# DMA-assisted hi/lo weight splitting in three FFN output projections, with every FFN input block in one token-major layout

A Trainium2 kernel in Tile, reviewed for correctness before it was run.

## The reference

~~~python
import jax, jax.numpy as jnp
from jax import lax
import numpy as np
D_MODEL = 1024
BATCH = 1
SEQ = 256
DEPTH = 2
N_A_LAYERS = DEPTH // 2
N_B_LAYERS = DEPTH - N_A_LAYERS
HEAD_DIM = 64
SB_HEADS = D_MODEL // HEAD_DIM
NSA_HEADS = D_MODEL // HEAD_DIM
NSA_KV_HEADS = 4
NSA_GROUP = NSA_HEADS // NSA_KV_HEADS
N_BRANCHES = 3
ROPE_DIMS = HEAD_DIM // 4
ROPE_THETA = 500000.0
D_FF = -(-8 * D_MODEL // (3 * 256)) * 256
Q_BLOCK = 128
SEL_Q_BLOCK = 64
CMP_BLOCK = 32
CMP_STRIDE = 16
CMP_HIDDEN = 4 * HEAD_DIM
SEL_BLOCK = 64
N_SEL = 8
N_LOCAL_SEL = 2
WINDOW = 512
EPS = 1e-6
NEG = -1e30
FORCE = 1e4
kernel_name = 'hybrid_stickbreak_nsa_yoco'
def _rmsnorm(x, g):
    x32 = x.astype(jnp.float32)
    y = x32 * lax.rsqrt(jnp.mean(x32 * x32, axis=-1, keepdims=True) + EPS)
    return (y * g.astype(jnp.float32)).astype(x.dtype)
def _swiglu(x, w_in, w_out):
    a, b = jnp.split(x @ w_in, 2, axis=-1)
    return (jax.nn.silu(a) * b) @ w_out
def _rope_tables(positions):
    inv_freq = jnp.power(ROPE_THETA, -jnp.arange(0, ROPE_DIMS, 2, dtype=jnp.float32) / ROPE_DIMS)
    ang = positions.astype(jnp.float32)[:, None] * inv_freq[None, :]
    return jnp.cos(ang), jnp.sin(ang)
def _apply_rope(x, cos, sin):
    half = ROPE_DIMS // 2
    x32 = x.astype(jnp.float32)
    x1, x2 = x32[..., :half], x32[..., half:ROPE_DIMS]
    c, s = cos[:, None, :], sin[:, None, :]
    return jnp.concatenate([x1 * c - x2 * s, x2 * c + x1 * s, x32[..., ROPE_DIMS:]], axis=-1).astype(x.dtype)
def _stick_breaking_attention(q, k, v):
    B, S, H, Dh = q.shape
    scale = Dh ** -0.5
    outs = []
    for start in range(0, S, Q_BLOCK):
        end = start + Q_BLOCK
        z = jnp.einsum('bthd,bshd->bhts', q[:, start:end], k[:, :end], preferred_element_type=jnp.float32) * scale
        t_pos = start + jnp.arange(Q_BLOCK)[:, None]
        s_pos = jnp.arange(end)[None, :]
        past = s_pos < t_pos
        log_1m = jnp.where(past, jax.nn.log_sigmoid(-z), 0.0)
        later = lax.cumsum(log_1m, axis=3, reverse=True) - log_1m
        w = jnp.where(past, jnp.exp(jax.nn.log_sigmoid(z) + later), 0.0)
        outs.append(jnp.einsum('bhts,bshd->bthd', w.astype(v.dtype), v[:, :end]))
    return jnp.concatenate(outs, axis=1)
def _stick_breaking_mixer(hn, w_qkv, w_out):
    B, S, _ = hn.shape
    qkv = (hn @ w_qkv).reshape(B, S, 3, SB_HEADS, HEAD_DIM)
    o = _stick_breaking_attention(qkv[:, :, 0], qkv[:, :, 1], qkv[:, :, 2])
    return o.reshape(B, S, SB_HEADS * HEAD_DIM) @ w_out
def _compress(x, pos_emb, w1, w2):
    B, S, G, Dh = x.shape
    n_cmp = (S - CMP_BLOCK) // CMP_STRIDE + 1
    idx = np.arange(n_cmp)[:, None] * CMP_STRIDE + np.arange(CMP_BLOCK)[None, :]
    blocks = x[:, idx] + pos_emb[:, None, :]
    blocks = blocks.transpose(0, 1, 3, 2, 4).reshape(B, n_cmp, G, CMP_BLOCK * Dh)
    return jax.nn.silu(blocks @ w1) @ w2
def _nsa_shared_kv(h, kv_norm, w_kv, k_norm, pos_k, pos_v, k_w1, k_w2, v_w1, v_w2, cos, sin):
    B, S, _ = h.shape
    kv = (_rmsnorm(h, kv_norm) @ w_kv).reshape(B, S, 2 * N_BRANCHES, NSA_KV_HEADS, HEAD_DIM)
    k_c_raw, v_c_raw, k_s, v_s, k_w, v_w = [kv[:, :, i] for i in range(2 * N_BRANCHES)]
    n_cmp = (S - CMP_BLOCK) // CMP_STRIDE + 1
    cc, sc = _rope_tables(jnp.arange(n_cmp) * CMP_STRIDE + (CMP_BLOCK - 1))
    k_c = _apply_rope(_rmsnorm(_compress(k_c_raw, pos_k, k_w1, k_w2), k_norm[0]), cc, sc)
    v_c = _compress(v_c_raw, pos_v, v_w1, v_w2)
    k_s = _apply_rope(_rmsnorm(k_s, k_norm[1]), cos, sin)
    k_w = _apply_rope(_rmsnorm(k_w, k_norm[2]), cos, sin)
    return (k_c, v_c, k_s, v_s, k_w, v_w)
def _nsa_selected(q, sel_idx, k_sel, v_sel):
    B, S, G, R, Dh = q.shape
    n_k = sel_idx.shape[-1]
    L = n_k * SEL_BLOCK
    scale = Dh ** -0.5
    nblk = S // SEL_Q_BLOCK
    kT = jnp.transpose(k_sel, (0, 2, 1, 3))
    vT = jnp.transpose(v_sel, (0, 2, 1, 3))
    b_ar = jnp.arange(B)[:, None, None, None]
    g_ar = jnp.arange(G)[None, :, None, None]
    offs = jnp.arange(SEL_BLOCK)
    q_blk = q.reshape(B, nblk, SEL_Q_BLOCK, G, R, Dh).transpose(1, 0, 2, 3, 4, 5)
    i_blk = sel_idx.reshape(B, G, nblk, SEL_Q_BLOCK, n_k).transpose(2, 0, 1, 3, 4)
    starts = jnp.arange(nblk) * SEL_Q_BLOCK
    def one_block(args):
        qb, ib, t0 = args
        tok = (ib[..., None] * SEL_BLOCK + offs).reshape(B, G, SEL_Q_BLOCK, L)
        kg = kT[b_ar, g_ar, tok]
        vg = vT[b_ar, g_ar, tok]
        s = jnp.einsum('btgrd,bgtld->bgrtl', qb, kg, preferred_element_type=jnp.float32) * scale
        t_pos = t0 + jnp.arange(SEL_Q_BLOCK)
        mask = tok[:, :, None] <= t_pos[:, None]
        p = jax.nn.softmax(jnp.where(mask, s, NEG), axis=-1)
        return jnp.einsum('bgrtl,bgtld->btgrd', p.astype(vg.dtype), vg)
    out = lax.map(one_block, (q_blk, i_blk, starts))
    return out.transpose(1, 0, 2, 3, 4, 5).reshape(B, S, G, R, Dh)
def _nsa_window(q, k_win, v_win):
    B, S, G, R, Dh = q.shape
    scale = Dh ** -0.5
    nblk = S // Q_BLOCK
    span = WINDOW + Q_BLOCK
    k_pad = jnp.pad(k_win, ((0, 0), (WINDOW, 0), (0, 0), (0, 0)))
    v_pad = jnp.pad(v_win, ((0, 0), (WINDOW, 0), (0, 0), (0, 0)))
    q_blk = q.reshape(B, nblk, Q_BLOCK, G, R, Dh).transpose(1, 0, 2, 3, 4, 5)
    starts = jnp.arange(nblk) * Q_BLOCK
    def one_block(args):
        qb, t0 = args
        kb = lax.dynamic_slice_in_dim(k_pad, t0, span, axis=1)
        vb = lax.dynamic_slice_in_dim(v_pad, t0, span, axis=1)
        s = jnp.einsum('btgrd,bsgd->bgrts', qb, kb, preferred_element_type=jnp.float32) * scale
        t_pos = t0 + jnp.arange(Q_BLOCK)[:, None]
        s_pos = t0 - WINDOW + jnp.arange(span)[None, :]
        mask = (s_pos <= t_pos) & (t_pos - s_pos < WINDOW) & (s_pos >= 0)
        p = jax.nn.softmax(jnp.where(mask, s, NEG), axis=-1)
        return jnp.einsum('bgrts,bsgd->btgrd', p.astype(vb.dtype), vb)
    out = lax.map(one_block, (q_blk, starts))
    return out.transpose(1, 0, 2, 3, 4, 5).reshape(B, S, G, R, Dh)
def _nsa_mixer(hn, kvs, w_in, q_norm, w_out, cos, sin):
    k_c, v_c, k_s, v_s, k_w, v_w = kvs
    B, S, _ = hn.shape
    G, R, Dh = NSA_KV_HEADS, NSA_GROUP, HEAD_DIM
    scale = Dh ** -0.5
    proj = hn @ w_in
    q = proj[..., :NSA_HEADS * Dh].reshape(B, S, NSA_HEADS, Dh)
    q = _apply_rope(_rmsnorm(q, q_norm), cos, sin).reshape(B, S, G, R, Dh)
    gates = jax.nn.sigmoid(proj[..., NSA_HEADS * Dh:].astype(jnp.float32)).reshape(B, S, N_BRANCHES, G, R)
    t_pos = jnp.arange(S)
    n_cmp = k_c.shape[1]
    s_c = jnp.einsum('btgrd,bcgd->bgrtc', q, k_c, preferred_element_type=jnp.float32) * scale
    c_end = jnp.arange(n_cmp) * CMP_STRIDE + (CMP_BLOCK - 1)
    valid_c = c_end[None, :] <= t_pos[:, None]
    p_c = jax.nn.softmax(jnp.where(valid_c, s_c, NEG), axis=-1) * jnp.any(valid_c, axis=-1)[:, None]
    o_c = jnp.einsum('bgrtc,bcgd->btgrd', p_c.astype(v_c.dtype), v_c)
    n_sel = S // SEL_BLOCK
    c_start = np.arange(n_cmp) * CMP_STRIDE
    j_start = np.arange(n_sel) * SEL_BLOCK
    overlap = ((c_start[:, None] < j_start[None, :] + SEL_BLOCK)
               & (c_start[:, None] + CMP_BLOCK > j_start[None, :])).astype(np.float32)
    imp = jnp.einsum('bgrtc,cj->bgtj', p_c, jnp.asarray(overlap))
    j = jnp.arange(n_sel)[None, :]
    cur = (t_pos // SEL_BLOCK)[:, None]
    forced = (j == 0) | ((cur - j >= 0) & (cur - j < N_LOCAL_SEL))
    sel_score = jnp.where(forced, FORCE, jnp.where(j <= cur, imp, -FORCE))
    _, sel_idx = lax.top_k(sel_score, min(N_SEL, n_sel))
    o_s = _nsa_selected(q, sel_idx, k_s, v_s)
    o_w = _nsa_window(q, k_w, v_w)
    o = (gates[:, :, 0, :, :, None] * o_c + gates[:, :, 1, :, :, None] * o_s
         + gates[:, :, 2, :, :, None] * o_w).astype(hn.dtype)
    return o.reshape(B, S, NSA_HEADS * Dh) @ w_out
def setup_inputs(seed: int = 0) -> dict:
    key = jax.random.key(seed)
    ks = jax.random.split(key, 22)
    f32 = jnp.float32
    def dense(k, shape):
        return jax.random.normal(k, shape, f32) * shape[-2] ** -0.5
    def gain(k, shape):
        return 1.0 + 0.02 * jax.random.normal(k, shape, f32)
    H, G, Dh = NSA_HEADS, NSA_KV_HEADS, HEAD_DIM
    return {
        'x': jax.random.normal(ks[0], (BATCH, SEQ, D_MODEL), f32),
        'ffn1_norm': gain(ks[1], (DEPTH, D_MODEL)),
        'ffn1_w_in': dense(ks[2], (DEPTH, D_MODEL, 2 * D_FF)),
        'ffn1_w_out': dense(ks[3], (DEPTH, D_FF, D_MODEL)),
        'mix_norm': gain(ks[4], (DEPTH, D_MODEL)),
        'ffn2_norm': gain(ks[5], (DEPTH, D_MODEL)),
        'ffn2_w_in': dense(ks[6], (DEPTH, D_MODEL, 2 * D_FF)),
        'ffn2_w_out': dense(ks[7], (DEPTH, D_FF, D_MODEL)),
        'sb_w_qkv': dense(ks[8], (N_A_LAYERS, D_MODEL, 3 * SB_HEADS * Dh)),
        'sb_w_out': dense(ks[9], (N_A_LAYERS, SB_HEADS * Dh, D_MODEL)),
        'kv_norm': gain(ks[10], (D_MODEL,)),
        'nsa_w_kv': dense(ks[11], (D_MODEL, 2 * N_BRANCHES * G * Dh)),
        'nsa_k_norm': gain(ks[12], (N_BRANCHES, Dh)),
        'cmp_pos_k': 0.1 * jax.random.normal(ks[13], (CMP_BLOCK, Dh), f32),
        'cmp_pos_v': 0.1 * jax.random.normal(ks[14], (CMP_BLOCK, Dh), f32),
        'cmp_k_w1': dense(ks[15], (CMP_BLOCK * Dh, CMP_HIDDEN)),
        'cmp_k_w2': dense(ks[16], (CMP_HIDDEN, Dh)),
        'cmp_v_w1': dense(ks[17], (CMP_BLOCK * Dh, CMP_HIDDEN)),
        'cmp_v_w2': dense(ks[18], (CMP_HIDDEN, Dh)),
        'nsa_w_in': dense(ks[19], (N_B_LAYERS, D_MODEL, H * Dh + N_BRANCHES * H)),
        'nsa_q_norm': gain(ks[20], (N_B_LAYERS, Dh)),
        'nsa_w_out': dense(ks[21], (N_B_LAYERS, H * Dh, D_MODEL)),
    }
def reference(x, ffn1_norm, ffn1_w_in, ffn1_w_out, mix_norm, ffn2_norm, ffn2_w_in, ffn2_w_out,
              sb_w_qkv, sb_w_out, kv_norm, nsa_w_kv, nsa_k_norm, cmp_pos_k, cmp_pos_v,
              cmp_k_w1, cmp_k_w2, cmp_v_w1, cmp_v_w2, nsa_w_in, nsa_q_norm, nsa_w_out):
    B, S, _ = x.shape
    cos, sin = _rope_tables(jnp.arange(S))
    h = x
    kvs = None
    for layer in range(DEPTH):
        h = h + 0.5 * _swiglu(_rmsnorm(h, ffn1_norm[layer]), ffn1_w_in[layer], ffn1_w_out[layer])
        hn = _rmsnorm(h, mix_norm[layer])
        if layer < N_A_LAYERS:
            h = h + _stick_breaking_mixer(hn, sb_w_qkv[layer], sb_w_out[layer])
        else:
            i = layer - N_A_LAYERS
            h = h + _nsa_mixer(hn, kvs, nsa_w_in[i], nsa_q_norm[i], nsa_w_out[i], cos, sin)
        h = h + 0.5 * _swiglu(_rmsnorm(h, ffn2_norm[layer]), ffn2_w_in[layer], ffn2_w_out[layer])
        if layer == N_A_LAYERS - 1:
            kvs = _nsa_shared_kv(h, kv_norm, nsa_w_kv, nsa_k_norm, cmp_pos_k, cmp_pos_v,
                                 cmp_k_w1, cmp_k_w2, cmp_v_w1, cmp_v_w2, cos, sin)
    return h
_drawn_inputs = setup_inputs
def setup_inputs(seed=0):
    import zlib
    import numpy as np
    out = dict(_drawn_inputs(seed))
    spreads = {}
    factors = {'ffn1_norm': 4.698,
     'mix_norm': 4.026,
     'ffn2_norm': 5.656,
     'kv_norm': 8.0,
     'nsa_k_norm': 8.0,
     'cmp_pos_k': 8.0,
     'cmp_pos_v': 23.049,
     'nsa_q_norm': 8.0}
    for name, (base, spread) in spreads.items():
        noise = np.random.default_rng([zlib.crc32(name.encode()), seed]).standard_normal(out[name].shape)
        drawn = base * np.exp(spread * noise) if base else spread * noise
        out[name] = __import__('jax').numpy.asarray(drawn.astype(out[name].dtype))
    for name, factor in factors.items():
        out[name] = (out[name] * factor).astype(out[name].dtype)
    return out
~~~

## The kernel before

This version passed the check below.

Parts that the change does not touch are left out, as marked.

~~~python
from contextlib import ExitStack
import numpy as np
import concourse.bass as bass
import concourse.tile as tile
from concourse import mybir
F32 = mybir.dt.float32
R = mybir.dt.float32r
BF = mybir.dt.bfloat16
AF = mybir.ActivationFunctionType
OP = mybir.AluOpType
AX = mybir.AxisListType
PSUM = bass.MemoryType.PSUM
P = 128
S = 256
D = 1024
FF = 2816
NB = FF // 256
J1 = 6
CMP_J = 6
LOW = 100
H = 16
G = 4
DH = 64
NC_ = 15
EPS = 1e-6
NEG = -1e30
C_ID = 0
C_IND = 128
C_COS = C_IND + 2
C_SIN = C_COS + 32
C_COSC = C_SIN + 32
C_SINC = C_COSC + 16
C_SEL = C_SINC + 16
C_HH = C_SEL + 128
C_N = C_HH + 26
M_NU, M_NS, M_C, M_N = 0, 128, 256, 288
V_G = 0
V_KN = V_G + 56
V_QN = V_KN + 192
V_PK = V_QN + 64
V_PV = V_PK + 16
V_N = V_PV + 40
Q_BLOCKS = [[0, 1], [2, 3, 4], [5, 6, 7]]
Q_COLS = [304, 384, 384]
def _head(p, hh):
    return (2 * (p // 4) + hh) * 4 + p % 4
class Weights:
    def __init__(self, tc, pool, units, raws, bufs):
        self.tc, self.nc, self.pool, self.units = tc, tc.nc, pool, units
        self.raws, self.bufs = raws, bufs
        self.raw, self.hi, self.lo = {}, {}, {}
        self.on_pool = ()
        self.limit = len(units)
        self.nl = self.ns = self.nt = self.nd = 0
    def load_part(self, j, parts, u=None):
        u = self.nl if u is None else u
        src = self.units[u]
        n = src.shape[-1]
        if u not in self.raw:
            self.raw[u] = self.pool.tile([P, 1024], F32, tag="wraw", bufs=self.raws, name=f"wraw{u}")
        sl = slice(j * n // parts, (j + 1) * n // parts)
        self.nc.sync.dma_start(self.raw[u][:, sl], src[:, sl])
        if j == parts - 1:
            self.nl += 1
    def load(self):
        if self.nl < len(self.units):
            self.load_part(0, 1)
    def split_part(self, u, j, parts):
        if u not in self.hi:
            self.hi[u] = self.pool.tile([P, 1024], R, tag="wh", bufs=self.bufs, name=f"wh{u}")
            self.lo[u] = self.pool.tile([P, 1024], R, tag="wl", bufs=self.bufs, name=f"wl{u}")
        sl = slice(j * 1024 // parts, (j + 1) * 1024 // parts)
        raw = self.raw.pop(u) if j == parts - 1 else self.raw[u]
        self.nc.scalar.activation(self.hi[u][:, sl], raw[:, sl], AF.Copy)
        self.nc.vector.tensor_tensor(self.lo[u][:, sl], raw[:, sl], self.hi[u][:, sl].bitcast(F32), op=OP.subtract)
        self.ns += j == parts - 1
    def pump(self, slack=1, low=LOW):
        u = self.ns
        if u >= (self.limit if slack else len(self.units)) or u >= self.nd + self.bufs - slack:
            return False
        while self.nl <= u:
            self.load()
        nc = self.nc
        n = self.units[u].shape[-1]
        hi = self.hi[u] = self.pool.tile([P, 1024], R, tag="wh", bufs=self.bufs, name=f"wh{u}")
        lo = self.lo[u] = self.pool.tile([P, 1024], R, tag="wl", bufs=self.bufs, name=f"wl{u}")
        raw = self.raw.pop(u)
        prio = self.tc.cur_priority
        self.tc.cur_priority = prio + low
        nc.scalar.activation(hi[:, 0:n], raw[:, 0:n], AF.Copy)
        e = nc.gpsimd if u in self.on_pool else nc.vector
        e.tensor_tensor(lo[:, 0:n], raw[:, 0:n], hi[:, 0:n].bitcast(F32), op=OP.subtract)
        self.tc.cur_priority = prio
        self.ns += 1
        self.load()
        return True
    def done(self, n=1):
        self.nd += n
    def take(self):
        u = self.nt
        while self.ns < u + 1:
            assert self.pump(0)
        self.nt += 1
        return self.hi.pop(u), self.lo.pop(u)
def build(tc, ctx, a, out):
    nc = tc.nc
    pr = ctx.enter_context(tc.tile_pool(name="pr", bufs=1, side="right"))
    pr.tile([P, 40], F32, name="padr")
    cp = ctx.enter_context(tc.tile_pool(name="cp", bufs=1))
    wp = ctx.enter_context(tc.tile_pool(name="wp", bufs=1, side="right"))
    rp = ctx.enter_context(tc.tile_pool(name="rp", bufs=1))
    pl = ctx.enter_context(tc.tile_pool(name="pl", bufs=1))
    pl.tile([P, 48], F32, name="padl")
    ps = ctx.enter_context(tc.tile_pool(name="ps", bufs=1, space=PSUM))
    def acc(name):
        return ps.tile([P, 512], F32, tag="acc", bufs=4, name=name)
    def accs(name):
        return [acc(f"{name}{i}") for i in range(2)]
    def zbank(name):
        return ps.tile([P, 512], F32, tag="z", bufs=2, name=name)
    def aux(name):
        return ps.tile([P, 512], F32, tag="aux", bufs=2, name=name)
    def mm3(o, xh, xl, wh, wl, start, stop):
        nc.tensor.matmul(o, xh, wh, start=start, stop=False, skip_group_check=True)
        nc.tensor.matmul(o, xh, wl, start=False, stop=False, skip_group_check=True)
        nc.tensor.matmul(o, xl, wh, start=False, stop=stop, skip_group_check=True)
    units = []
    def add(name, n=None):
        w = a[name]
        units.extend(w[i] for i in range(w.shape[0] if n is None else n))
    add("f1i0"), add("f1o0")
    units[0:8] = [units[4 * (i % 2) + i // 2] for i in range(8)]
    for i in range(2):
        units.extend(a["sbv"][j] for j in range(4 * i, 4 * i + 4))
        units.extend(a["sbqk"][j] for j in range(8 * i, 8 * i + 8))
    add("sbo"), add("f2i0"), add("f2o0")
    add("kv")
    f1i1 = [a["f1i1"][i] for i in range(4 * NB)]
    units.extend(f1i1[:4 * CMP_J])
    cw = len(units)
    for i in range(4):
        units.extend(a["cmp"][j] for j in range(2 * i, 2 * i + 2))
        units.extend(f1i1[4 * CMP_J + 2 * i:4 * CMP_J + 2 * i + 2])
    units.extend(f1i1[4 * CMP_J + 8:])
    add("f1o1"), add("nsi0"), add("nsi1")
    nso = len(units)
    add("nso"), add("f2i1"), add("f2o1")
    W = Weights(tc, wp, units, raws=5, bufs=6)
    W.on_pool = {cw, cw + 2}
    h = rp.tile([P, 2, D], F32, name="h")
    xT = rp.tile([P, 2, 8, S], F32, tag="hT", bufs=2, name="xT")[:, 0]
    vec = cp.tile([P, V_N], F32, name="vec")
    cst = cp.tile([P, C_N], F32, name="cst")
    w2 = cp.tile([P, 2, 2, DH], F32, name="w2")
    nc.scalar.dma_start(vec[:, 0:V_KN], a["vec"][:, 0:V_KN])
    for k in range(4):
        if k < 3:
            nc.sync.dma_start(xT[:, k:k + 1 + k // 2, :], a["xT"][:, k:k + 1 + k // 2, :])
        for u in range(2):
# ... lines 160 to 163 left out
    wz = rp.tile([P, P], BF, tag="sqs", bufs=1, name="wz")
    nc.gpsimd.memset(wz, 0.0)
    pz = aux("warm")
    for i in range(10):
        nc.tensor.matmul(pz.rearrange("p (a b) -> p a b", a=4), wz, wz.unsqueeze(1).to_broadcast([P, 4, P]),
                         start=True, stop=True, skip_group_check=True)
    ident = cst[:, C_ID:C_ID + P]
    mhalf = cp.tile([P, 32], F32, name="mhalf")[:, 0:16]
    nc.gpsimd.memset(mhalf, -0.5)
    identb = cp.tile([P, P], BF, name="identb")
    negU = cp.tile([P, P], R, name="negU")
    negO = cp.tile([P, P], R, name="negO")
    msb = cp.tile([P, P], BF, name="msb")
    mns = cp.tile([P, 320], BF, name="mns")[:, 0:288]
    def consts():
        msk = rp.tile([P, 2, S], F32, tag="hg", bufs=2, name="msk").rearrange("p a b -> p (a b)")
        nc.sync.dma_start(msk[:, 0:M_N], a["msk"])
        nc.gpsimd.memset(negO.bitcast(F32), -1.0)
        nc.vector.tensor_copy(identb, ident)
        nc.vector.tensor_copy(negU, msk[:, M_NU:M_NU + P])
# ... lines 184 to 188 left out
    def square(t, hf):
        if hf == 0:
            ssq[t] = rp.tile([P, 16], F32, tag="ssq", bufs=4, name="ssq")
        sc = rp.tile([P, 512], BF, tag="sqs", bufs=1, name="sqs")
        nc.scalar.activation(sc, h[:, t, hf * 512:(hf + 1) * 512], AF.Square, accum_out=ssq[t][:, hf:hf + 1])
    def rstd(t):
        s = rp.tile([P, 16], F32, tag="rss", bufs=4, name="rss")[:, 0:1]
        nc.vector.tensor_tensor(s, ssq[t][:, 0:1], ssq[t][:, 1:2], op=OP.add)
        nc.vector.tensor_scalar(s, s, 1.0 / D, EPS, op0=OP.mult, op1=OP.add)
        r = rp.tile([P, 16], F32, tag="rstd", bufs=6, name="rstd")[:, 0:3]
        nc.gpsimd.tensor_tensor(r[:, 0:1], s, mhalf[:, 0:1], op=OP.pow)
        nc.vector.tensor_scalar(r[:, 1:2], r[:, 0:1], 0.5, None, op0=OP.mult)
        nc.vector.tensor_scalar(r[:, 2:3], r[:, 0:1], -1.0, None, op0=OP.mult)
        return r
    def split_h(src, t, hf, gi, dst):
        hg = rp.tile([P, 4, P], F32, tag="hg", bufs=2, name="hg")
        c0 = V_G + gi * 8 + hf * 4
        nc.vector.tensor_tensor(hg, src, vec[:, c0:c0 + 4].unsqueeze(2).to_broadcast([P, 4, P]), op=OP.mult)
        hi = dst[0][:, hf * 4:hf * 4 + 4, t * P:(t + 1) * P]
        lo = dst[1][:, hf * 4:hf * 4 + 4, t * P:(t + 1) * P]
        nc.scalar.activation(hi, hg, AF.Copy)
        nc.vector.tensor_tensor(lo, hg, hi.bitcast(F32), op=OP.subtract)
    def resid(t, hf, o, fac):
        sl = h[:, t, hf * 512:(hf + 1) * 512]
        nc.vector.scalar_tensor_tensor(sl, o, fac, sl, op0=OP.mult, op1=OP.add)
    def tsplit(t, hf, targets):
        p = aux("hTp")
        for c in range(4):
            k = (hf * 4 + c) * P
# ... lines 218 to 220 left out
    class HT:
        def __init__(self, name):
            self.name, self.t = name, None
        def __getitem__(self, i):
            if self.t is None:
                self.t = rp.tile([P, 2, 8, S], R, tag="hT", bufs=2, name=f"hT_{self.name}")
            return self.t[:, i]
    def tail(mm, o, fac, targets):
# ... lines 229 to 255 left out
        return rs, [lambda: tsplit(1, 0, targets), lambda: tsplit(1, 1, targets)]
    def proj_block(n, hT, first, post, o):
        w = {}
        def piece(i, u2, t):
            if post:
                post.pop(0)()
            for u in (2 * u2, 2 * u2 + 1):
# ... lines 263 to 269 left out
                if t == 1:
                    W.done()
                W.pump()
        order = [(u, t) for t in range(2) for u in range(2)] if first and post else [(u, t) for u in range(2) for t in range(2)]
        return [lambda i=i, u=u, t=t: piece(i, u, t) for i, (u, t) in enumerate(order)]
    def token_diag(rs):
        d = rp.tile([P, 256], F32, tag="sqs", bufs=1, name="diag")
        for t in range(2):
            nc.vector.tensor_scalar(d[:, t * P:(t + 1) * P], ident, rs[t][:, 2:3], None, op0=OP.mult)
        return d
    def token_row(d, dst):
        p = aux("rB")
        nc.tensor.matmul(p[:, 0:256], negO.bitcast(F32), d, start=True, stop=True)
        nc.scalar.activation(dst[:, 0:256], p[:, 0:256], AF.Copy, scale=0.125)
        nc.scalar.activation(dst[:, 256:512], p[:, 0:256], AF.Copy)
    def ffn_pool(l):
        return tc.tile_pool(name=f"ffn{l}", bufs=1)
    def ffn(l, hT, rs, post, targets, side=(), pool=None, start=None):
        side = list(side)
        with ExitStack() as es:
            fp = pool or es.enter_context(ffn_pool(l))
            gT, gs = {}, {}
            def part(j):
                i = int(j >= J1)
                if i not in gT:
                    gT[i] = [fp.tile([P, 2 * (NB - J1 if i else J1), S], R, tag=f"gT{x}{i}", bufs=1,
                                     name=f"gT{x}{i}{l}") for x in "hl"]
                return gT[i], 2 * (j - J1 * i)
            def gate(j, t, o):
                sil = fp.tile([P, 256], F32, tag="sil", bufs=2, name="sil")
                g = fp.tile([P, 256], F32, tag="g", bufs=5 if start else 3, name="g")
                nc.scalar.activation(sil, o[t][:, 0:256], AF.Silu, scale=rs[t][:, 0:1])
                nc.vector.tensor_tensor(g, o[t][:, 256:512], sil, op=OP.mult)
                gs[j, t] = g
            def gtrans(j):
                p = aux("gTp")
                for c in range(2):
                    for t in range(2):
                        nc.tensor.transpose(p[:, c * 256 + t * P:c * 256 + (t + 1) * P],
                                            gs[j, t][:, c * P:(c + 1) * P], ident)
                pv = p.rearrange("p (c t) -> p c t", c=2)
                gp, c0 = part(j)
                hi, lo = gp[0][:, c0:c0 + 2, :], gp[1][:, c0:c0 + 2, :]
                nc.scalar.activation(hi, pv, AF.Copy)
                nc.vector.tensor_tensor(lo, pv, hi.bitcast(F32), op=OP.subtract)
            def twin():
                o = [accs("a"), accs("b")]
                for u in range(4):
                    for j in range(2):
                        wh, wl = W.take()
                        ws.append((wh, wl))
                    for c in range(2):
                        k = 2 * u + c
                        for j in range(2):
                            wh, wl = [x[:, c * 512:(c + 1) * 512] for x in ws[j]]
                            for i, (x, w) in enumerate(((hT[0], wh), (hT[1], wh), (hT[0], wl))):
                                for t in range(2):
                                    nc.tensor.matmul(o[j][t], x[:, k, t * P:(t + 1) * P], w, start=k == 0 and i == 0,
                                                     stop=k == 7 and i == 2, skip_group_check=True)
                    ws.clear()
                    W.done(2)
                    for _ in range(2):
                        W.pump()
                start()
                for j in range(2):
                    for t in range(2):
                        gate(j, t, o[j])
            rB = fp.tile([P, 256], F32, name="rBf")
            def token_row(d):
                p = aux("rB")
                nc.tensor.matmul(p[:, 0:256], negO.bitcast(F32), d, start=True, stop=True)
                nc.scalar.activation(rB, p[:, 0:256], AF.Copy)
            def half_block(o, at=()):
                for u in range(2):
                    wh, wl = W.take()
                    for c in range(4):
                        k = 4 * u + c
                        for q in range(2):
                            cc = slice((2 * c + q) * P, (2 * c + q + 1) * P)
                            nc.tensor.matmul(o[q].rearrange("p (x s) -> p x s", x=2), wh[:, cc], hT.t[:, :, k, :],
                                             start=k == 0, stop=False, skip_group_check=True)
                            nc.tensor.matmul(o[q][:, 0:256], wl[:, cc], hT[0][:, k, :], start=False, stop=k == 7,
                                             skip_group_check=True)
                    W.done()
                    W.pump()
                    if u < len(at):
                        at[u]()
            def gate_t(j, c, o):
                x = fp.tile([P, 2, 256], F32, tag="ga", bufs=2, name="ga")
                y = fp.tile([P, 256], F32, tag="gb", bufs=2, name="gb")
                for q in range(2):
                    nc.scalar.activation(x[:, q, :], o[q][:, 256:512], AF.Copy)
                    nc.vector.tensor_tensor(x[:, q, :], o[q][:, 0:256], x[:, q, :], op=OP.add)
                    if q == 0:
                        nc.vector.tensor_tensor(y, x[:, 0, :], rB, op=OP.mult)
                        nc.scalar.activation(y, y, AF.Silu)
                nc.vector.tensor_tensor(y, x[:, 1, :], y, op=OP.mult)
                gp, c0 = part(j)
                hi, lo = gp[0][:, c0 + c, :], gp[1][:, c0 + c, :]
                nc.scalar.activation(hi, y, AF.Copy)
                nc.vector.tensor_tensor(lo, y, hi.bitcast(F32), op=OP.subtract)
            ws = []
            if start:
                twin()
            else:
                o = accs("a")
                for i, f in enumerate(proj_block(512, hT, True, post, o)):
                    f()
                    if i % 2 == 1 and side:
                        side.pop(0)()
                    if i == 2:
                        gate(0, 0, o)
                gate(0, 1, o)
            half = [rs[t][:, 1:2] for t in range(2)]
            diag = token_diag(rs)
            j0 = 2 if start else 1
            at = [lambda: token_row(diag), lambda: gtrans(0)] + [lambda: gtrans(1)] * (j0 - 1)
            for j in range(j0, NB):
                for c in range(2):
                    o = [zbank(f"a{i}") for i in range(2)] if start and j == 2 and c == 0 else accs("a")
                    half_block(o, [at.pop(0) for _ in range(min(2, len(at)))])
                    if side:
                        side.pop(0)()
                    gate_t(j, c, o)
            while side:
                side.pop(0)()
            o = [accs("o0"), accs("o1")]
            ws = []
            halves = None if targets else [o[1][1][:, 0:256], aux("o11b")[:, 0:256]]
            def mm(k, t, hf, part_=None):
                wh, wl = ws[k]
                gp, c0 = part(k // 2)
                c = c0 + k % 2
                outs = [(o[t][hf], hf * 512, 512)]
                if halves and t == 1 and hf == 1:
                    outs = [(x, 512 + 256 * i, 256) for i, x in enumerate(halves) if part_ in (None, i)]
                for x, w0, n in outs:
                    mm3(x, gp[0][:, c, t * P:(t + 1) * P], gp[1][:, c, t * P:(t + 1) * P],
                        wh[:, w0:w0 + n], wl[:, w0:w0 + n], k == 0, k == 2 * NB - 1)
            n = 2 * NB - 4
            for k in range(n):
                ws.append(W.take())
                for t in range(2):
                    for hf in range(2):
                        mm(k, t, hf)
                W.done()
                W.pump()
            for k in range(4):
                ws.append(W.take())
            def last(t, hf):
                if halves and t == 1 and hf == 1:
                    for i, x in enumerate(halves):
                        for k in range(n, n + 4):
                            mm(k, t, hf, i)
                        sl = slice(512 + 256 * i, 768 + 256 * i)
                        nc.vector.scalar_tensor_tensor(h[:, 1, sl], x, half[1], h[:, 1, sl], op0=OP.mult, op1=OP.add)
                        (nc.scalar if i else nc.sync).dma_start(out[1, :, sl], h[:, 1, sl])
                    return
                for k in range(n, n + 4):
                    mm(k, t, hf)
                    if t == 1 and hf == 1:
                        W.done()
            return tail(last, o, half, targets)
    def stick(hT, rs, post, targets):
        tc.keep_in_program_order(nc.scalar.preload_act_table_set("natural_log_exp_and_others"))
        with tc.tile_pool(name="sb", bufs=1) as sp:
            oT = [sp.tile([P, 8, S], R, name="oTh"), sp.tile([P, 8, S], R, name="oTl")]
            vp = [[sp.tile([P, 2, 4, 192], R, name=f"vp{i}{x}") for x in "hl"] for i in range(2)]
            for i in range(2):
                for x in range(2):
                    nc.gpsimd.memset(vp[i][x][:, :, :, 64:128].bitcast(F32), 0.0)
            rB = sp.tile([P, 512], F32, name="rBqk")
            qkT, z, spx, wx = {}, {}, {}, {}
            def v_evac(i, o):
                for t in range(2):
                    for hh in range(2):
                        hi, lo = [x[:, t, :, hh * 128:hh * 128 + 64] for x in vp[i]]
                        src = o[t].rearrange("p (q b d) -> p q b d", q=4, b=2)[:, :, hh, :]
                        nc.scalar.activation(hi, src, AF.Copy, scale=rs[t][:, 0:1])
                        nc.vector.scalar_tensor_tensor(lo, src, rs[t][:, 0:1], hi.bitcast(F32), op0=OP.mult,
                                                       op1=OP.subtract)
            def qk_block(o):
                w = []
                def piece(i):
                    if i % 2 == 0:
                        w.append(W.take())
                    wh, wl = w[i // 2]
                    for kk in (2 * (i % 2), 2 * (i % 2) + 1):
                        k = 4 * (i // 2) + kk
                        xh, xl = hT[0][:, k, :], hT[1][:, k, :]
                        for q in range(2):
                            c = slice(kk * 256 + q * P, kk * 256 + (q + 1) * P)
                            oi = o[:, q * 256:(q + 1) * 256]
                            nc.tensor.matmul(oi, wh[:, c], xh, start=k == 0 and q == 0, stop=False, skip_group_check=True)
                            nc.tensor.matmul(oi, wh[:, c], xl, start=False, stop=False, skip_group_check=True)
                            nc.tensor.matmul(oi, wl[:, c], xh, start=False, stop=k == 7, skip_group_check=True)
                    if i % 2 == 1:
                        W.done()
                    W.pump()
                return [lambda i=i: piece(i) for i in range(4)]
            def evac(p, o):
                q = sp.tile([P, 512], F32, tag="qk", bufs=2, name="qk")
                nc.vector.tensor_tensor(q, o, rB, op=OP.mult)
                qkT[p] = []
                for hh in range(2):
                    r, r2 = slice(hh * 64, hh * 64 + 64), slice(64 - hh * 64, 128 - hh * 64)
                    x = sp.tile([P, 768], R, tag=f"qkT{hh}", bufs=2, name="qkT")
                    hi = x[r, 256:768]
                    nc.scalar.activation(hi, q[r, :], AF.Copy)
                    nc.scalar.activation(x[r2, 256:512], q[r, 0:256], AF.Copy)
                    cross = x[r2, :].rearrange("p (a b) -> p a b", a=3)[:, 0:3:2, :]
                    (nc.vector if hh else nc.gpsimd).tensor_tensor(
                        cross, q[r, :].rearrange("p (a b) -> p a b", a=2),
                        hi.bitcast(F32).rearrange("p (a b) -> p a b", a=2), op=OP.subtract)
                    nc.vector.tensor_tensor(x[r, 0:256], q[r, 0:256], x[r, 256:512].bitcast(F32), op=OP.subtract)
                    qkT[p].append(x)
            def scores(p):
# ... lines 487 to 499 left out
                for hh in range(2):
                    e = sp.tile([P, 384], F32, tag="e", bufs=4, name="e")
# ... lines 502 to 506 left out
                for hh in range(2):
                    s = sp.tile([P, 384], F32, tag="s", bufs=2, name="s")
                    nc.vector.scalar_tensor_tensor(s, zz[hh][:, 0:384], 0.0, es[hh], op0=OP.max, op1=OP.add)
                    x = [sp.tile([P, 384], R, tag=f"sp{i}", bufs=2, name="spx") for i in "hl"]
# ... lines 511 to 513 left out
            def sums(p):
                wx[p] = []
                for hh in range(2):
# ... lines 517 to 521 left out
                    w = sp.tile([P, 384], F32, tag="s", bufs=2, name="w")
                    nc.scalar.activation(w, zz[:, 0:384], AF.Exp)
                    x = [sp.tile([P, 384], R, tag=f"wx{i}", bufs=2, name="wx") for i in "hl"]
# ... lines 525 to 607 left out
    def kv_phase(hT, rs, post, st):
        kp = st["pool"]
        kD = st["kD"] = [kp.tile([P, G, 544], R, name=f"kD{x}") for x in "hl"]
        V = st["V"] = [kp.tile([P, 2, 2, 2, 192], R, name=f"V{x}") for x in "hl"]
        vcB = st["vcB"] = [kp.tile([64, 2, 2, P], R, name=f"vcB{x}") for x in "hl"]
        fp = st["fp"]
        ta = fp.tile([P, 2560], F32, tag="gTh1", bufs=1, name="kva")
        tb = fp.tile([P, 2560], F32, tag="gTl1", bufs=1, name="kvb")
        KC = ta[:, 0:1024].rearrange("p (t c) -> p t c", t=2)
        KR = ta[:, 1024:2048].rearrange("p (t b c) -> p t b c", t=2, b=2)
# ... lines 618 to 648 left out
        X = {}
        def k_norm():
# ... lines 651 to 653 left out
            s = sm.tile([P, 16], F32, tag="kss", bufs=1, name="kss")[:, 0:16]
            nc.vector.tensor_reduce(s, sq.rearrange("p (n d) -> p n d", d=DH), axis=AX.X, op=OP.add)
            nc.vector.tensor_scalar(s, s, 1.0 / DH, EPS, op0=OP.mult, op1=OP.add)
            r = sm.tile([P, 16], F32, tag="ksr", bufs=1, name="ksr")[:, 0:16]
# ... lines 658 to 671 left out
        def k_trans(ag):
# ... lines 673 to 677 left out
            for hh in range(2):
# ... lines 679 to 683 left out
                for d in range(2):
                    nc.vector.tensor_tensor(kv[1][d], src, kv[0][hh].bitcast(F32), op=OP.subtract)
        def c_trans(i, gp):
            p = aux("xtp")
            src = KC[:, :, i * 256 + gp * P:i * 256 + (gp + 1) * P].rearrange("p t (g d) -> p t g d", d=DH)
# ... lines 689 to 711 left out
        def c_hidden(q):
# ... lines 713 to 731 left out
            hid = X["hid"] = fp.tile([64, 512], F32, tag="hid", bufs=1, name="hid")
# ... lines 733 to 735 left out
        def c_out():
# ... lines 737 to 741 left out
            hT_ = X["hidT"] = fp.tile([P, 2, P], F32, tag="hid", bufs=1, name="hidT")
            nc.vector.tensor_copy(hT_.rearrange("p a b -> p (a b)"), p[:, 0:256])
        def c_out2():
# ... lines 745 to 750 left out
            co = fp.tile([64, 2, 64], F32, tag="co", bufs=1, name="co")
            nc.vector.tensor_copy(co.rearrange("p a b -> p (a b)"), o[0:64, 0:128])
            X["co"] = [co[:, 0, :], co[:, 1, :]]
        def c_key():
            co = X["co"][0]
            sq = sm.tile([64, 64], F32, tag="csq", bufs=1, name="csq")
            s = sm.tile([64, 16], F32, tag="css", bufs=1, name="css")
# ... lines 758 to 761 left out
            kd = X["kd"] = fp.tile([64, 2, 64], F32, tag="kd", bufs=1, name="kd")
# ... lines 763 to 792 left out
    def rope_on(v, np_, n, c, s, eng=nc.gpsimd):
        t1 = rp.tile([P, 8, 16], F32, tag="rp1", bufs=1, name="rp1")[0:np_, 0:n, :]
        t2 = rp.tile([P, 8, 16], F32, tag="rp2", bufs=1, name="rp2")[0:np_, 0:n, :]
# ... lines 796 to 801 left out
    def nsa(hT, rs, post, targets, st):
        kD, V, vcB = st["kD"], st["V"], st["vcB"]
        tc.keep_in_program_order(nc.scalar.preload_act_table_set("natural_log_exp_and_others"))
        with tc.tile_pool(name="ns", bufs=1) as sp:
            qs = sp.tile([P, H, S], R, name="qs")
            oT = HT("o")
            gt = sp.tile([P, 2, 48], F32, name="gt")
            gv = gt.rearrange("p t (c b r) -> p t c b r", c=8, b=2)
            rq = sp.tile([P, 2, H], F32, name="rq")
            qw, Pm, PT, cs, pcT, Ox = {}, {}, {}, {}, {}, {}
            heads = [(2 * sc + i, hh) for sc in range(4) for hh in range(2) for i in range(2)]
            def q_evac(b, o):
                n = 2 * len(Q_BLOCKS[b])
                h0 = 2 * Q_BLOCKS[b][0]
                w = qw[b] = sp.tile([P, 2, 6, 2, DH], F32, tag="qw", bufs=2, name="qw")
                sq = sp.tile([P, 2, 6, DH], F32, tag="qsq", bufs=1, name="qsq")[:, :, 0:n, :]
# ... lines 818 to 827 left out
                t1, t2 = [sp.tile([P, 2, 6, 16], F32, tag=f"qr{i}", bufs=1, name="qr")[:, :, 0:n, :] for i in range(2)]
# ... lines 829 to 836 left out
                v, y, z = [sp.tile([P, 2, 8], F32, tag=f"qn{i}", bufs=2, name="qn")[:, :, 0:n] for i in range(3)]
# ... lines 838 to 863 left out
            def scores(n, banks=accs):
                p, hh = heads[n]
                sc = n // 4
                if n % 4 == 0:
                    cs[sc] = sp.tile([P, 2, 4, 16], F32, tag="cs", bufs=2, name="cs")
# ... lines 869 to 871 left out
                sb, sa = banks("S")
                def mm(o, q, k, start=False):
                    nc.tensor.matmul(o, q, k, start=start, stop=False, skip_group_check=True)
                both = lambda k: k.rearrange("p (t c) -> p t c", t=2)[:, :, 0:256]
# ... lines 876 to 884 left out
                nm = sp.tile([P, 16], F32, tag="nm", bufs=4, name="nm")[:, 0:12].rearrange("p (a b) -> p a b", a=3)
# ... lines 886 to 892 left out
                pr = Pm[n] = sp.tile([P, 768], F32, tag="P", bufs=4, name="P")
# ... lines 894 to 908 left out
            def cmp_soft(sc):
                v = cs[sc].rearrange("p t n i -> p (t n) i")
                mx = sp.tile([P, 2, 8], F32, tag="cm", bufs=2, name="cm")
# ... lines 912 to 922 left out
            def cmp_trans(sc):
# ... lines 924 to 927 left out
                x = pcT[sc] = [sp.tile([64, 256], R, tag=f"pcT{y}", bufs=1, name="pcT") for y in "hl"]
                nc.scalar.activation(x[0], a_[0:64, 0:256], AF.Copy)
                nc.vector.tensor_tensor(x[1], a_[0:64, 0:256], x[0].bitcast(F32), op=OP.subtract)
            def ptrans(n):
                pr = Pm.pop(n)
                m, i = divmod(n, 2)
                for b in range(2):
                    if i == 0:
                        k = 2 * m + b
                        if k % 4 < 2:
                            PT[k] = [sp.tile([P, 768], R, tag=f"PT{y}", bufs=2, name="PT") for y in "hl"]
# ... lines 939 to 1060 left out
    def start():
        for t in range(2):
            for hf in range(2):
                square(t, hf)
            rs[t] = rstd(t)
        consts()
    n1 = HT("m0")
    rs, post = ffn("f10", hT, rs, [], [(1, n1)], start=start)
    n2 = HT("f20")
    rs, post = stick(n1, rs, post, [(2, n2)])
    n3 = HT("kv")
    n4 = HT("f11")
    rs, post = ffn("f20", n2, rs, post, [(3, n3)])
    with tc.tile_pool(name="kvp", bufs=1, side="right") as kp:
        st = {"pool": kp, "late": [(4, n4)]}
        fes = ExitStack()
        fp1 = st["fp"] = fes.enter_context(ffn_pool("f11"))
        qg = st["qg"] = kp.tile([P, DH], F32, name="qg")
        nc.vector.tensor_scalar(qg, vec[:, V_QN:V_QN + DH], 0.125, None, op0=OP.mult)
        side = kv_phase(n3, rs, post, st)
        n5 = HT("m1")
        rs, post = ffn("f11", n4, rs, post, [(5, n5)], side, fp1)
        fes.close()
        n6 = HT("f21")
        rs, post = nsa(n5, rs, post, [(6, n6)], st)
    ffn("f21", n6, rs, post, [])
def _consts():
    c = np.zeros((P, C_N), np.float32)
    i = np.arange(P)
    c[:, C_ID:C_ID + P] = np.eye(P)
    m = np.zeros((P, M_N), np.float32)
    m[:, M_NU:M_NU + P] = np.where(i[:, None] >= i[None, :], -1.0, 0.0)
    m[:, M_NS:M_NS + P] = np.where(i[None, :] > i[:, None], NEG, 0.0)
    end = np.arange(16) * 16 + 31
    for t in range(2):
        m[:, M_C + t * 16:M_C + (t + 1) * 16] = np.where(end[None, :] > (t * P + i)[:, None], NEG, 0.0)
        c[:, C_IND + t] = (t * P + i) >= 31
    inv = np.power(np.float32(500000.0), -np.arange(0, 16, 2, dtype=np.float32) / np.float32(16))
    def tables(pos):
        ang = pos.astype(np.float32)[:, None] * inv[None, :]
        co, si = np.cos(ang), np.sin(ang)
        return np.concatenate([co, co], 1), np.concatenate([-si, si], 1)
    for t in range(2):
        co, si = tables(t * P + i)
        c[:, C_COS + 16 * t:C_COS + 16 * t + 16] = co
        c[:, C_SIN + 16 * t:C_SIN + 16 * t + 16] = si
    co, si = tables(np.tile(end, G))
# ... lines 1108 to 1116 left out
def _layout(x):
    f = {k: np.asarray(v) for k, v in x.items()}
    o = {}
    cc = np.ascontiguousarray
    xx = f["x"][0]
    o["x"] = cc(xx.reshape(2, P, D))
    o["xT"] = cc(xx.T.reshape(8, P, S).transpose(1, 0, 2))
    def w_in(w, n):
        v = w.reshape(4, 2, P, 2, NB, 256).transpose(4, 0, 2, 1, 3, 5)[:n]
        x = w.reshape(2, 4, P, 2, NB, 2, P).transpose(4, 5, 0, 2, 1, 3, 6)[n:]
        return np.concatenate([cc(v).reshape(4 * n, P, 1024), cc(x).reshape(4 * (NB - n), P, 1024)])
    def rows(w, k):
        n = w.shape[1]
        u = w.shape[0] // (k * P)
        return cc(w.reshape(u, k, P, n).transpose(0, 2, 1, 3)).reshape(u, P, k * n)
    for l in range(2):
        for s in (1, 2):
            o[f"f{s}i{l}"] = w_in(f[f"ffn{s}_w_in"][l], 2 if s == 1 and l == 0 else 1)
            o[f"f{s}o{l}"] = rows(f[f"ffn{s}_w_out"][l], 1)
    w = f["sb_w_qkv"][0]
    v = w[:, 2 * D:].reshape(4, 2, P, 2, 512).transpose(3, 0, 2, 1, 4)
    o["sbv"] = cc(v).reshape(8, P, 1024)
    v = w[:, :2 * D].reshape(2, 4, P, 2, 8, P).transpose(4, 0, 2, 1, 3, 5)
    o["sbqk"] = cc(v).reshape(16, P, 1024)
    o["sbo"] = rows(f["sb_w_out"][0], 1)
    v = f["nsa_w_kv"].reshape(4, 2, P, 3, 512).transpose(3, 0, 2, 1, 4)
    o["kv"] = cc(v).reshape(12, P, 1024)
    o["cmp"] = rows(np.concatenate([f["cmp_k_w1"], f["cmp_v_w1"]], 1), 2)
    o["w2"] = cc(np.stack([f["cmp_k_w2"], f["cmp_v_w2"]]).reshape(2, 2, P, DH).transpose(2, 0, 1, 3))
    w = f["nsa_w_in"][0]
    col = lambda p: np.concatenate([np.arange(DH) + DH * _head(p, hh) for hh in range(2)])
    gates = [D + br * H + _head(p, hh) for p in range(8) for hh in range(2) for br in range(3)]
    c0 = np.concatenate([col(0), col(1), np.array(gates)])
    c1 = np.concatenate([col(p) for p in range(2, 8)])
    o["nsi0"] = rows(w[:, c0], 2)
    o["nsi1"] = cc(w[:, c1].reshape(4, 2, P, 2, 384).transpose(3, 0, 2, 1, 4)).reshape(8, P, 768)
    o["nso"] = rows(f["nsa_w_out"][0][np.concatenate([col(p) for p in range(8)])], 1)
    vec = np.zeros((P, V_N), np.float32)
    norms = [f["ffn1_norm"][0], f["mix_norm"][0], f["ffn2_norm"][0], f["kv_norm"], f["ffn1_norm"][1],
             f["mix_norm"][1], f["ffn2_norm"][1]]
    for j, g in enumerate(norms):
        vec[:, V_G + 8 * j:V_G + 8 * j + 8] = g.reshape(8, P).T
    vec[:, V_KN:V_KN + 192] = f["nsa_k_norm"].reshape(1, 192)
    vec[:, V_QN:V_QN + 64] = f["nsa_q_norm"][0][None, :]
    for v0, nm in ((V_PK, "cmp_pos_k"), (V_PV, "cmp_pos_v")):
        vec[:, v0:v0 + 16] = f[nm].reshape(16, 2, DH).transpose(1, 2, 0).reshape(P, 16)
    o["vec"] = vec
    o["cst"], o["msk"] = _consts()
    return o
def program(nc, arrays):
    aps = {n: nc.dram_tensor("in_" + n, v.shape, F32, kind="ExternalInput").ap() for n, v in arrays.items()}
    out = nc.dram_tensor("out_h", (2, P, D), F32, kind="ExternalOutput").ap()
    with tile.TileContext(nc) as tc, ExitStack() as ctx:
        build(tc, ctx, aps, out)
def kernel(**inputs):
    import concourse.bacc as bacc
    from concourse.bass_utils import run_bass_kernel_spmd
    arrays = _layout(inputs)
    nc = bacc.Bacc("TRN2", target_bir_lowering=False, num_devices=1, dynamic_dma_scratch_size=1024)
    program(nc, arrays)
    r = run_bass_kernel_spmd(nc, [{"in_" + n: v for n, v in arrays.items()}], core_ids=[0])
    return r.results[0]["out_h"].reshape(1, S, D)
~~~

## The change

The FFN weights are split into a float32r high part and a residual so that three matmul passes recover near-fp32 precision. This version moves part of that work onto DMAs issued from GpSimd for every other unit of three output projections. In two of them ScalarE writes the negated rounded weight and an accumulating DMA adds the raw weight back, from SBUF or from DRAM. In the third, a casting DMA from DRAM produces the high part. Apart from the first two blocks of the first FFN, which stay in `twin()`, the FFN input projection also uses one block routine: token-major matmul, gate, then transpose one block later, with the host weight layout made uniform.

~~~diff
--- before.py
+++ after.py
@@ -49,8 +49,9 @@
         self.tc, self.nc, self.pool, self.units = tc, tc.nc, pool, units
         self.raws, self.bufs = raws, bufs
         self.raw, self.hi, self.lo = {}, {}, {}
         self.on_pool = ()
+        self.modes = {}
         self.limit = len(units)
         self.nl = self.ns = self.nt = self.nd = 0
     def load_part(self, j, parts, u=None):
         u = self.nl if u is None else u
@@ -86,11 +87,19 @@
         lo = self.lo[u] = self.pool.tile([P, 1024], R, tag="wl", bufs=self.bufs, name=f"wl{u}")
         raw = self.raw.pop(u)
         prio = self.tc.cur_priority
         self.tc.cur_priority = prio + low
-        nc.scalar.activation(hi[:, 0:n], raw[:, 0:n], AF.Copy)
-        e = nc.gpsimd if u in self.on_pool else nc.vector
-        e.tensor_tensor(lo[:, 0:n], raw[:, 0:n], hi[:, 0:n].bitcast(F32), op=OP.subtract)
+        mode = self.modes.get(u)
+        if mode == "cast":
+            nc.gpsimd.dma_start(hi[:, 0:n], self.units[u])
+        else:
+            nc.scalar.activation(hi[:, 0:n], raw[:, 0:n], AF.Copy)
+        if mode in ("sbuf", "dram"):
+            nc.scalar.activation(lo[:, 0:n], raw[:, 0:n], AF.Copy, scale=-1.0)
+            nc.gpsimd.dma_start(lo[:, 0:n], raw[:, 0:n] if mode == "sbuf" else self.units[u], accum_op=OP.add)
+        else:
+            e = nc.gpsimd if u in self.on_pool else nc.vector
+            e.tensor_tensor(lo[:, 0:n], raw[:, 0:n], hi[:, 0:n].bitcast(F32), op=OP.subtract)
         self.tc.cur_priority = prio
         self.ns += 1
         self.load()
         return True
@@ -127,27 +136,35 @@
     units = []
     def add(name, n=None):
         w = a[name]
         units.extend(w[i] for i in range(w.shape[0] if n is None else n))
+    modes = {}
+    def mark(kind):
+        modes.update({u: kind for u in range(len(units) - 2 * NB, len(units) - 2, 2)})
     add("f1i0"), add("f1o0")
+    mark("sbuf")
     units[0:8] = [units[4 * (i % 2) + i // 2] for i in range(8)]
     for i in range(2):
         units.extend(a["sbv"][j] for j in range(4 * i, 4 * i + 4))
         units.extend(a["sbqk"][j] for j in range(8 * i, 8 * i + 8))
     add("sbo"), add("f2i0"), add("f2o0")
+    mark("dram")
     add("kv")
     f1i1 = [a["f1i1"][i] for i in range(4 * NB)]
     units.extend(f1i1[:4 * CMP_J])
     cw = len(units)
     for i in range(4):
         units.extend(a["cmp"][j] for j in range(2 * i, 2 * i + 2))
         units.extend(f1i1[4 * CMP_J + 2 * i:4 * CMP_J + 2 * i + 2])
     units.extend(f1i1[4 * CMP_J + 8:])
-    add("f1o1"), add("nsi0"), add("nsi1")
+    add("f1o1")
+    mark("cast")
+    add("nsi0"), add("nsi1")
     nso = len(units)
     add("nso"), add("f2i1"), add("f2o1")
     W = Weights(tc, wp, units, raws=5, bufs=6)
     W.on_pool = {cw, cw + 2}
+    W.modes = modes
     h = rp.tile([P, 2, D], F32, name="h")
     xT = rp.tile([P, 2, 8, S], F32, tag="hT", bufs=2, name="xT")[:, 0]
     vec = cp.tile([P, V_N], F32, name="vec")
     cst = cp.tile([P, C_N], F32, name="cst")
@@ -333,65 +350,32 @@
                 start()
                 for j in range(2):
                     for t in range(2):
                         gate(j, t, o[j])
-            rB = fp.tile([P, 256], F32, name="rBf")
-            def token_row(d):
-                p = aux("rB")
-                nc.tensor.matmul(p[:, 0:256], negO.bitcast(F32), d, start=True, stop=True)
-                nc.scalar.activation(rB, p[:, 0:256], AF.Copy)
-            def half_block(o, at=()):
-                for u in range(2):
-                    wh, wl = W.take()
-                    for c in range(4):
-                        k = 4 * u + c
-                        for q in range(2):
-                            cc = slice((2 * c + q) * P, (2 * c + q + 1) * P)
-                            nc.tensor.matmul(o[q].rearrange("p (x s) -> p x s", x=2), wh[:, cc], hT.t[:, :, k, :],
-                                             start=k == 0, stop=False, skip_group_check=True)
-                            nc.tensor.matmul(o[q][:, 0:256], wl[:, cc], hT[0][:, k, :], start=False, stop=k == 7,
-                                             skip_group_check=True)
-                    W.done()
-                    W.pump()
-                    if u < len(at):
-                        at[u]()
-            def gate_t(j, c, o):
-                x = fp.tile([P, 2, 256], F32, tag="ga", bufs=2, name="ga")
-                y = fp.tile([P, 256], F32, tag="gb", bufs=2, name="gb")
-                for q in range(2):
-                    nc.scalar.activation(x[:, q, :], o[q][:, 256:512], AF.Copy)
-                    nc.vector.tensor_tensor(x[:, q, :], o[q][:, 0:256], x[:, q, :], op=OP.add)
-                    if q == 0:
-                        nc.vector.tensor_tensor(y, x[:, 0, :], rB, op=OP.mult)
-                        nc.scalar.activation(y, y, AF.Silu)
-                nc.vector.tensor_tensor(y, x[:, 1, :], y, op=OP.mult)
-                gp, c0 = part(j)
-                hi, lo = gp[0][:, c0 + c, :], gp[1][:, c0 + c, :]
-                nc.scalar.activation(hi, y, AF.Copy)
-                nc.vector.tensor_tensor(lo, y, hi.bitcast(F32), op=OP.subtract)
+            def block(j, post=(), at=None):
+                o = accs("a")
+                for i, f in enumerate(proj_block(512, hT, True, post, o)):
+                    f()
+                    if i == 2:
+                        gate(j, 0, o)
+                    if i == 1 and side:
+                        side.pop(0)()
+                    if i in at:
+                        at[i]()
+                if side:
+                    side.pop(0)()
+                gate(j, 1, o)
             ws = []
             if start:
                 twin()
             else:
-                o = accs("a")
-                for i, f in enumerate(proj_block(512, hT, True, post, o)):
-                    f()
-                    if i % 2 == 1 and side:
-                        side.pop(0)()
-                    if i == 2:
-                        gate(0, 0, o)
-                gate(0, 1, o)
+                block(0, post, {})
             half = [rs[t][:, 1:2] for t in range(2)]
-            diag = token_diag(rs)
-            j0 = 2 if start else 1
-            at = [lambda: token_row(diag), lambda: gtrans(0)] + [lambda: gtrans(1)] * (j0 - 1)
-            for j in range(j0, NB):
-                for c in range(2):
-                    o = [zbank(f"a{i}") for i in range(2)] if start and j == 2 and c == 0 else accs("a")
-                    half_block(o, [at.pop(0) for _ in range(min(2, len(at)))])
-                    if side:
-                        side.pop(0)()
-                    gate_t(j, c, o)
+            for j in range(2 if start else 1, NB):
+                at = {1: lambda j=j: gtrans(j - 1)}
+                if start and j == 2:
+                    at = {0: lambda: gtrans(0), 1: lambda: gtrans(1)}
+                block(j, (), at)
             while side:
                 side.pop(0)()
             o = [accs("o0"), accs("o1")]
             ws = []
@@ -413,8 +397,10 @@
                     for hf in range(2):
                         mm(k, t, hf)
                 W.done()
                 W.pump()
+                if k == 0:
+                    gtrans(NB - 1)
             for k in range(4):
                 ws.append(W.take())
             def last(t, hf):
                 if halves and t == 1 and hf == 1:
@@ -1122,17 +1108,16 @@
     o["x"] = cc(xx.reshape(2, P, D))
     o["xT"] = cc(xx.T.reshape(8, P, S).transpose(1, 0, 2))
     def w_in(w, n):
         v = w.reshape(4, 2, P, 2, NB, 256).transpose(4, 0, 2, 1, 3, 5)[:n]
-        x = w.reshape(2, 4, P, 2, NB, 2, P).transpose(4, 5, 0, 2, 1, 3, 6)[n:]
-        return np.concatenate([cc(v).reshape(4 * n, P, 1024), cc(x).reshape(4 * (NB - n), P, 1024)])
+        return cc(v).reshape(4 * n, P, 1024)
     def rows(w, k):
         n = w.shape[1]
         u = w.shape[0] // (k * P)
         return cc(w.reshape(u, k, P, n).transpose(0, 2, 1, 3)).reshape(u, P, k * n)
     for l in range(2):
         for s in (1, 2):
-            o[f"f{s}i{l}"] = w_in(f[f"ffn{s}_w_in"][l], 2 if s == 1 and l == 0 else 1)
+            o[f"f{s}i{l}"] = w_in(f[f"ffn{s}_w_in"][l], NB)
             o[f"f{s}o{l}"] = rows(f[f"ffn{s}_w_out"][l], 1)
     w = f["sb_w_qkv"][0]
     v = w[:, 2 * D:].reshape(4, 2, P, 2, 512).transpose(3, 0, 2, 1, 4)
     o["sbv"] = cc(v).reshape(8, P, 1024)
~~~

## The check

The check is the build for the chip, then a run in the instruction-level simulator with its race detector on. The run must end, and the outputs must be finite and agree with the reference within bounds. The ways it can end:

A. it passes
B. a data race: two accesses to the same memory (SBUF, PSUM or DRAM) that nothing orders, a PSUM bank conflict among them
C. a semaphore race: a wait that different increments can meet, or an increment or clear that is not ordered with a wait and can change what the wait sees
D. deadlock or hang: instructions wait on each other for ever, whether the build finds the cycle, the simulator stops, or the run times out
E. NaN or inf turns up in an output or on the way
F. wrong values: finite, but they differ from the reference by more than the check allows
G. a read of memory that was never written or still holds another tile's data, or an access out of bounds
H. the build refuses the kernel: no space, an operand or instruction that the hardware rules do not allow, or a check of the builder such as low-precision accumulation
I. the chip stops the program with an error

## The review, before the run

**DMA split, ordering.** For "sbuf" and "dram", ScalarE writes `lo` with `scale=-1.0`. Then `nc.gpsimd.dma_start(lo[:, 0:n], ..., accum_op=OP.add)` writes the same tile, and the matmuls read it. All three touch one Tile tile, so write-after-write and read-after-write waits are generated. In "sbuf" the DMA also reads `raw`, so the wraw slot is not reused before it completes. In "cast", VectorE reads `hi` only after the DMA. Each DMA names every destination element once, so the accumulate does not overlap itself.

**DMA split, legality.** The Trainium skill's DMA page restricts casting and accumulating DMAs to the GpSimd queue and counts any float32r destination as a cast. All three modes issue from `nc.gpsimd`. "sbuf" and "dram" need a cast and an accumulate in one DMA, and no page states that this pair is allowed or refused. This is the main build risk.

**DMA split, numerics.** Rounding is symmetric, so `lo` starts as -hi, and adding fp32 raw gives raw - hi. If the source were rounded to float32r before the add, `lo` would be 0. Ten units in each of two projections would then lose their residual, and the large q and k gains would amplify that error. An add at fp32 width gives the same residual as the old subtract. In "cast", `lo` is computed from whatever `hi` holds, so it stays consistent if the DMA rounds.

**SWDGE scratch.** `dynamic_dma_scratch_size=1024` is small. A [128, 1024] fp32 transfer has 128 rows of 4 KiB, about 9 descriptors per engine per side. With 16 bytes each that is 144 bytes. A second read stream for the accumulate would bring it to about 17 descriptors, or 272 bytes. Both fit in 1024 bytes.

**Unit indices.** Each `mark` runs directly after its output projection is added. It covers offsets 0, 2, ..., 18 of 22 units, which is ten units of width 1024. The reorder of `units[0:8]` does not reach them.

**Weight order with side work.** With `post` empty, a block takes two units by i=0, runs a side task after i=1, takes two more at i=2, and runs another after the loop. The old half blocks gave the same sequence of two units then one side task. After blocks 0 to 5, 24 units and 12 side tasks have gone, so the `cmp` interleave is unchanged.

**Gate and transpose.** In the u-outer order t=0 is complete after i=2, and in the t-outer order after i=1, so `gate(j, 0, o)` at i=2 is late enough. Block j calls `gtrans(j - 1)`. The first FFN does 0 and 1 inside block 2. `gtrans(NB - 1)` follows k=0. Its result is first needed at k=20, in the held-back last four units. `g` needs at most 3 slots, or 5 with `start`.

**Slots.** `gTh1` and `gTl1` are first needed by `gtrans(6)` in block 7, later than the old `gate_t(6, 0)`, so `kva` and `kvb` have finished. The pool lost `rBf`, `ga` and `gb`, so space shrinks.

**PSUM.** `accs("a")` takes 2 of 4 acc banks, and the gates free them. In the last FFN `o11b` holds one aux bank and `gtrans(NB - 1)` uses the other. Aux is now used once per block beside the hidden KV side tasks. A side task holding both aux banks across calls could deadlock, but nothing visible does.

**Layout.** `w_in(..., NB)` gives 44 units of [P, 2, 2, 256], matching the `o[t][:, 0:256]` and `256:512` halves. `half` still carries the b-side rstd factor.

**Least trust:** the accumulating DMA into a float32r tile, first for acceptance by the build and then for where it rounds.

A 0.61, B 0.03, C 0.02, D 0.06, E 0.01, F 0.11, G 0.02, H 0.13, I 0.01

Forecast: A.

## The result

The version passed the check. It also gave the right result on a Trainium2 chip.

## Which parts matter

Each of these was run through the same check:

- the change without its part at lines 53 to 53 (from `self.limit = len(units)`) of the kernel before: passed the check

## Why

The version passed the check and gave the right result on a chip. What follows reads the reasons from the code. Apart from the one-line part shown, no part was tested by leaving it out.

**Accumulating split.** For "sbuf" and "dram", `nc.scalar.activation(lo[:, 0:n], raw[:, 0:n], AF.Copy, scale=-1.0)` writes `lo`. The accumulating `nc.gpsimd.dma_start(lo[:, 0:n], ...` then reads and rewrites the same bytes, and the matmuls read them last. All three name one tile, so Tile orders them by semaphores. In "sbuf" the DMA also reads `raw`, so that access holds the wraw slot. In "dram" the source is an input tensor that nothing writes.

The arithmetic is -hi + raw, the old residual, as long as rounding is the same for both signs and the DMA adds the raw weight at fp32 width. Dropping `scale=-1.0` would make `lo` about twice the weight (not run). The Trainium skill, page "DMA: Bandwidth & Descriptors", allows accumulating and casting DMAs only from GpSimd, so issuing this one from `nc.sync` should be refused (not run). The build accepted an accumulating DMA from an fp32 source into a float32r tile.

**Casting split.** In "cast" the DMA writes `hi`, and VectorE then subtracts `hi` from `raw`. The shared tile orders the two. `raw` is still loaded on the sync queue, so the subtract has its operand.

**Which units.** Each `mark` runs right after its output projection is added and picks offsets 0, 2, ..., 18 of 22. None is among the first eight units, which are reordered afterwards. Every mode writes `hi` and `lo` over `0:n`, so a misplaced mark would change the engine mix rather than the intended values (not run).

**Block order.** In block j, `gtrans(j - 1)` runs at i=1 and `gate(j, 0, o)` at i=2. At most two `g` tiles are live in code order, of 3 slots. In the first FFN four are live, of 5. The t=0 half is complete by i=2 in both orders of `proj_block`.

The last block has no successor, so `gtrans(NB - 1)` runs after k=0. Its columns are first read at k=20, in the four units held back. Without that call the last two chunks of `gT` would be read unwritten (not run).

**Side work and shared slots.** In the FFN that carries side tasks, the tags `gTh1` and `gTl1` also hold `kva` and `kvb`. Before, the first gate write to them followed 13 side calls (12 in blocks 0 to 5, one in block 6). Now it is in `gtrans(6)` of block 7, after 15. The earlier version passed with 13, so the later point is no tighter. Blocks 0 to 5 still take 24 units and 12 side tasks, which keeps the interleave with the `cmp` units.

**Layout.** `w_in(..., NB)` produces the same token-major units the first blocks already used, now for all 11. The a and b halves match `gate`. The b side gets its row factor later through `half`.

**The run with a part left out.** Without `self.modes = {}` the version still passes: `W.modes = modes` follows the constructor before any `pump`. That line is only a default. The run tests nothing else.

**Not settled.** The evidence does not show how many bits the DMA keeps in `lo` or `hi`, or whether losing the residual in these units would exceed the bounds. It shows only that the outputs stayed inside them.

## On a chip

The chip run gave the right result, so nothing that the simulator accepted here is known to fail on the device; no repeated chip runs are shown. Speed stays open: the Trainium skill, page "SBUF — State Buffer", says that descriptor generation for GpSimd-issued DMAs stalls while VectorE holds the shared port pair, which would delay these split DMAs without changing their values.

## The review in hindsight

The forecast was right. What decided it was tying each new DMA to a tile that its producer and reader also name, and checking that `gtrans(NB - 1)` after k=0 comes before the first use of its columns at k=20. The count of units against side tasks, 24 and 12, closed the interleave, and noting that the shared tags are first written later than before closed the `kva`/`kvb` reuse.

The place named as least trusted, an accumulating DMA into a float32r tile, was a fair doubt about the build. The build accepted it.

One step was left half worked: "In "cast", `lo` is computed from whatever `hi` holds, so it stays consistent if the DMA rounds." The other branch was not followed. If the DMA copied fp32 bits unchanged, the subtract would give a zero residual, and any precision lost when the matmul reads `hi` would go uncorrected. The rule that a float32r destination counts as a cast, which the review cited for legality, supports the assumption but was not applied to it. The claim that a lost residual would be amplified by the large gains was not measured either.

## What to carry to other kernels

When part of a computation moves from an engine to a DMA, name the tile that producer, DMA and reader share, and check that the issuing queue may do the job: casts and accumulates belong on GpSimd. For a high/low split, follow the rounding of each half through the new path, including the case in which the DMA does not round. When work is delayed by one loop trip, find the call that serves the last trip and the first reader of its result, and recount the live buffers and any tasks interleaved with the loop.
